# A change to a kernel

A Trainium2 kernel in raw Bass. Each change is traced through the code before it is run; then its result is given, and at the end why.

## The inputs

From the reference program:

~~~python
D_MODEL = 2048
BATCH = 1
SEQ = 256
DEPTH = 2
BLOCK_Q = 128
RMS_EPS = 1e-6
ROPE_THETA = 10000.0
MASK_VALUE = -1e30
DA_HEADS = 8
DA_QK_DIM = 128
DA_V_DIM = 2 * DA_QK_DIM
DA_WIDTH = DA_HEADS * DA_V_DIM
LAMBDA_STD = 0.1
SB_HEADS = 16
SB_HEAD_DIM = 128
SB_WIDTH = SB_HEADS * SB_HEAD_DIM
SEGMENT_SIZES = (
    2 * DA_HEADS * DA_QK_DIM,
    2 * DA_HEADS * DA_QK_DIM,
    DA_WIDTH,
    DA_WIDTH,
    SB_WIDTH,
    SB_WIDTH,
    SB_WIDTH,
    SB_WIDTH,
    D_MODEL,
    D_MODEL,
)
IN_COLS = sum(SEGMENT_SIZES)
N_META = 16
D_MIX = D_MODEL
CONV_W = D_MIX // 4
CONV_K = 31
HEAD_DIM = 64
N_HEADS = (D_MIX // 2) // HEAD_DIM
N_KV = 4
GROUP = N_HEADS // N_KV
ATT_W = N_HEADS * HEAD_DIM
KV_W = N_KV * HEAD_DIM
WINDOW = 128
BLOCK = 128
ROT_DIM = HEAD_DIM // 4
ROPE_THETA_2 = 500000.0
LRU_W = D_MIX // 4
LRU_HEADS = 8
LRU_HEAD_DIM = LRU_W // LRU_HEADS
LRU_CONV_K = 4
LRU_C = 8.0
IN_TOTAL = sum(IN_WIDTHS)
OUT_IN = CONV_W + ATT_W + LRU_W
LN_EPS = 1e-5
def setup_inputs(seed=0):
    out = dict(first_inputs(seed))
    for name, value in second_inputs(seed + 1).items():
        if name != "x":
            out[name + "_2"] = value
    return out
def setup_inputs(seed=0):
    import zlib
    import numpy as np
    out = dict(_drawn_inputs(seed))
    spreads = {}
    factors = {'norm_gain': 3.489,
     'qk_q_gain': 8.0,
     'qk_k_gain': 8.0,
     'lambda_k2': 7.725,
     'subln_gain': 8.0,
     'ln_in_g_2': 2.858,
     'conv_dw_b_2': 8.0,
     'conv_ln_g_2': 52.799,
     'conv_ln_b_2': 51.985,
     'conv_pw_b_2': 38.121,
     'attn_sinks_2': 45.672,
     'lru_conv_b_2': 8.0,
     'lru_ba_2': 200.0,
     'lru_bx_2': 64.0,
     'ln_in_b_2': 4.047}
    for name, (base, spread) in spreads.items():
        noise = np.random.default_rng([zlib.crc32(name.encode()), seed]).standard_normal(out[name].shape)
        drawn = base * np.exp(spread * noise) if base else spread * noise
        out[name] = __import__('jax').numpy.asarray(drawn.astype(out[name].dtype))
    for name, factor in factors.items():
        out[name] = (out[name] * factor).astype(out[name].dtype)
    return out
~~~

## The kernel

This version passes the check below. Parts that the changes do not touch are left out, as marked.

~~~python
from contextlib import ExitStack
import math
import numpy as np
import concourse.bass as bass
from concourse import mybir
F32 = mybir.dt.float32
F32R = mybir.dt.float32r
ACT = mybir.ActivationFunctionType
ALU = mybir.AluOpType
AX = mybir.AxisListType
P = 128
DEPTH = 2
D = 2048
SEQ = 256
KC = D // P
NT = SEQ // P
HALF = 1024
RING = 4
HALVES = D * 512 // P // HALF
HEADS = 16
UNITS1 = 2 * HEADS + 16 + 4
# ... lines 22 to 33 left out
TOK = META + SEQ
HD = 64
LN_EPS = 1e-5
CONV_K, LRU_K = 31, 4
ALPHA = (2.0 * DEPTH) ** 0.25
LRU_C = 8.0
UNITS2 = 14
U2 = DEPTH * UNITS1
# ... lines 42 to 51 left out
R2_LNG, R2_LNB, R2_PWB = R2_DWB + 4, R2_DWB + 8, R2_DWB + 12
# ... lines 53 to 56 left out
R2_POSTB = R2_POSTG + KC
# ... lines 58 to 63 left out
class Memory:
    def __init__(self, nc, ctx):
        self.nc, self.ctx = nc, ctx
        self.at = 16512
    def place(self, name, shape, dt=F32, at=None):
        size = -(-4 * int(np.prod(shape[1:])) // 64) * 64
        offset = self.at if at is None else at
        if at is None:
            self.at += size
        return self.nc.alloc_sbuf_tensor_at(name, list(shape), dt, offset=offset)
    def psum(self, name, shape):
        return self.ctx.enter_context(self.nc.psum_tensor(name, list(shape), F32))
    def sem(self, name):
        return self.ctx.enter_context(self.nc.semaphore(name))
    def sems(self, name, n):
        return [self.sem(f"{name}{i}") for i in range(n)]
def build_program(nc, weights, x_in, consts1, params1, kept1, rope1, meta_in, ln_in, consts2, params2,
                  mats2, out):
    with ExitStack() as ctx:
        mem = Memory(nc, ctx)
        sem, sems = mem.sem, mem.sems
        raw = mem.place("raw", [P, RING, HALF])
        w_hi = mem.place("w_hi", [P, RING, HALF], F32R)
# ... lines 87 to 89 left out
        raw_loaded = sems("raw_loaded", RING)
        hi_ready = sem("hi_ready")
        split_ready = sem("split_ready")
        split_free = sems("split_free", RING)
        acc_ready = sem("acc_ready")
# ... lines 95 to 138 left out
        qk_evac, qk_sq, qk_sum, rotating, qk_rs, qn_ready = (
            sem(n) for n in ("qk_evac", "qk_sq", "qk_sum", "rotating", "qk_rs", "qn_ready"))
        qkT_turned, qkT_copied, scored = sem("qkT_turned"), sem("qkT_copied"), sem("scored")
        maxed, probs, mixing, mixed, aT_turned, aT_copied = (
            sem(n) for n in ("maxed", "probs", "mixing", "mixed", "aT_turned", "aT_copied"))
        sp_steps, sp_ln, sp_sum, sp_ready, cumulated, w_arg, w_ready = (
            sem(n) for n in ("sp_steps", "sp_ln", "sp_sum", "sp_ready", "cumulated", "w_arg", "w_ready"))
        av_ready, o_sq, head_steps, o_rs, u_ready = (sem(n) for n in ("av_ready", "o_sq", "head_steps", "o_rs", "u_ready"))
        uT_turned, uT_hi, uT_lo = sem("uT_turned"), sem("uT_hi"), sem("uT_lo")
        vz_evac, z_tanh, z_half, z_ready = (sem(n) for n in ("vz_evac", "z_tanh", "z_half", "z_ready"))
        gate_tanh, gate_ready, ya_ready, yb_ready, y_ready = (
            sem(n) for n in ("gate_tanh", "gate_ready", "ya_ready", "yb_ready", "y_ready"))
        yT_turned, yT_hi, yT_lo, x_added = sem("yT_turned"), sem("yT_hi"), sem("yT_lo"), sem("x_added")
        mem.at = stack_base + 4 * NT * D
# ... lines 153 to 158 stand in the diff
        par2 = mem.place("par2", [P, R2_COLS])
        SS = mem.place("SS", [P, 2, S_COLS])
# ... lines 161 to 166 left out
        IG = mem.place("IG", [P, 4, TOK])
# ... lines 168 to 170 left out
        mem.at = stack_base
# ... lines 172 to 187 left out
        in_rstd, in_ready, turned2, f_ready = (sem("in_rstd"), sem("in_ready"), sem("turned2"), sem("f_ready"))
        f_hi, f_lo, par2_loaded, in2_loaded = (sem("f_hi"), sem("f_lo"), sem("par2_loaded"), sem("in2_loaded"))
        set2, prep, prep_exp, tile_ready = (sem("set2"), sem("prep"), sem("prep_exp"), sem("tile_ready"))
        tile_copied, tile_added, kv2_turned, k2_ready = (sem("tile_copied"), sem("tile_added"), sem("kv2_turned"), sem("k2_ready"))
        v2_copied, q_rotated, q_cos, q_ready = (sem("v2_copied"), sem("q_rotated"), sem("q_cos"), sem("q_ready"))
        scored2, attending, a_exp, p_turned = (sem("scored2"), sem("attending"), sem("a_exp"), sem("p_turned"))
        pt_copied, ptm_copied, o_ready, o_copied = (sem("pt_copied"), sem("ptm_copied"), sem("o_ready"), sem("o_copied"))
        silu_tanh, silu_ready, sigmoids, glu_ready = (sem("silu_tanh"), sem("silu_ready"), sem("sigmoids"), sem("glu_ready"))
        conv_dve, conv_pool, rconv, gate_ready2 = (sem("conv_dve"), sem("conv_pool"), sem("rconv"), sem("gate_ready2"))
        gate_min, gate_tanh2, ln_sums, ln_dve = (sem("gate_min"), sem("gate_tanh2"), sem("ln_sums"), sem("ln_dve"))
        ln_act, ln_pool, pw_ready, pw_gated = (sem("ln_act"), sem("ln_pool"), sem("pw_ready"), sem("pw_gated"))
        r_exp, r_abs, r_spl, a_tanh = (sem("r_exp"), sem("r_abs"), sem("r_spl"), sem("a_tanh"))
        i_x, u_sqrt, lru_dve, attn_out = (sem("i_x"), sem("u_sqrt"), sem("lru_dve"), sem("attn_out"))
# ... lines 201 to 207 stand in the diff
            if j == 0:
                return eng.tensor_scalar(o, x, par2[:, w:w + 1], par2[:, R2_DWB + ch:R2_DWB + ch + 1], ALU.mult, ALU.add)
            return eng.scalar_tensor_tensor(o[:, j:TOK], x[:, 0:TOK - j], par2[:, w:w + 1], o[:, j:TOK], ALU.mult, ALU.add)
        block = ctx.enter_context(nc.Block())
        n_halves = weights.shape[0]
# ... lines 213 to 241 left out
        def _(pool):
# ... lines 243 to 245 left out
            def scale(*operands):
                pool.sem_inc(scale_due, 1)
                return pool.tensor_scalar(*operands)
# ... lines 249 to 323 left out
            pool.wait_ge(x_added, 4 * DEPTH)
# ... lines 325 to 333 left out
            scale(var_in, ss_in, 1.0 / D, LN_EPS, ALU.mult, ALU.add).then_inc(in_var, 1)
            pool.wait_ge(in_var, 1)
# ... lines 336 to 341 stand in the diff
                done = [0]
                def chain(ins):
# ... lines 344 to 346 left out
                lam = par2[:, R2_LAM:R2_LAM + 4]
# ... lines 348 to 369 left out
            def cos_part(l, c):
                pool.wait_ge(tile_copied, 40 * l + 4 + c + 1)
                pool.wait_ge(q_ready, 2 * (8 * l + c))
                pool.tensor_tensor(Qc[:, :], PJ[:, 4 + c, :], cst2[:, E_COS:E_COS + TOK], ALU.mult).then_inc(q_cos, 1)
            def silu(l, k, n):
                x = PJ[:, 4 * k:4 * k + 4, :]
                pool.wait_ge(silu_tanh, 4 * l + n + 1)
# ... lines 377 to 401 stand in the diff
                pool.wait_ge(silu_ready, 4 * l + n)
                pool.tensor_tensor(g, g, PJ[:, 4 + 4 * a:8 + 4 * a, :], ALU.mult).then_inc(attn_out, 1)
            with pool.Fori(0, DEPTH) as l:
# ... lines 405 to 407 left out
                v, g = PJ[:, 4 * CVAL:4 * CVAL + 4, :], PJ[:, 4 * CGLU:4 * CGLU + 4, :]
                pool.wait_ge(tile_copied, 40 * l + 4 * CGLU + 4)
                scale(g, g, 0.5, 0.5, ALU.mult, ALU.add).then_inc(sigmoids, 1)
# ... lines 411 to 418 stand in the diff
                pool.wait_ge(gate_tanh2, 8 * (l + 1))
                scale(IG[:, :, :], IG[:, :, :], 0.5, 0.5, ALU.mult, ALU.add).then_inc(sigmoids, 1)
                RM, RT = PJ[:, 0:4, :], PJ[:, 4 * RX:4 * RX + 4, :]
# ... lines 422 to 425 left out
                pool.tensor_tensor(RM, RM, spl.unsqueeze(2).to_broadcast([P, 4, TOK]), ALU.mult).then_inc(r_spl, 1)
# ... lines 427 to 436 stand in the diff
                silu(l, CGATE, 2)
# ... lines 438 to 440 left out
                pool.wait_ge(post_dve, 23 * l + 1)
# ... lines 442 to 463 stand in the diff
                    act.wait_ge(hT_turned, 8 * l + f + 1)
                    for c in (2 * f, 2 * f + 1):
                        ins = act.activation(hT[0][:, c, :], work[:, f % 4, c % 2 * SEQ:(c % 2 + 1) * SEQ], ACT.Copy,
                                             scale=kept[:, c:c + 1])
                    ins.then_inc(hT_hi, 1)
            def evac_vz(m):
                u = first_unit(m, None) + 1
                act.wait_ge(acc_ready, u + 1)
                act.activation(VZ[:, :, :, :].rearrange("p t a n -> p t (a n)"), acc[:, 2:4, :], ACT.Copy).then_inc(vz_evac, 1)
                act.wait_ge(vz_evac, m["n"] + 1)
                act.activation(TZ[:, :, :], VZ[:, :, 1, :], ACT.Tanh, scale=0.5).then_inc(z_tanh, 1)
# ... lines 475 to 478 left out
            def copy_qkT(m):
                act.wait_ge(qkT_turned, m["n"] + 1)
                scale = 1.0 if m["kind"] == "DA" else P ** -0.5
# ... lines 482 to 492 left out
            def softplus(m):
# ... lines 494 to 499 left out
                act.activation(SM[:, :, :], SM[:, :, :], ACT.Ln, bias=1.0).then_inc(sp_ln, 1)
# ... lines 501 to 508 left out
            def u_hi(m):
                act.wait_ge(uT_turned, m["n"] + 1)
                dst = (uaT if m["kind"] == "DA" else ubT)[0]
                act.activation(dst[:, bass.ds(2 * m["i"], 2), :], work[:, 0, :].rearrange("p (c n) -> p c n", c=2), ACT.Copy)\
# ... lines 513 to 520 stand in the diff
                    copy_qkT(prev)
# ... lines 522 to 542 left out
            def y_hi(l, f):
                act.wait_ge(yT_turned, 8 * l + f + 1)
                act.activation(hT[0][:, 2 * f:2 * f + 2, :], work[:, f % 4, :].rearrange("p (c n) -> p c n", c=2), ACT.Copy)\
                    .then_inc(yT_hi, 1)
            with act.Fori(0, DEPTH) as l:
                layer_start(l)
                layer_steps(act, l, step)
                g0 = UNITS1 * l + 2 * HEADS
                split(g0 + 2, 0, 4)
                evac_gate(l, 0, 1)
                split(g0 + 2, 4, 16)
                with act.Fori(1, 4) as j:
                    split(g0 + 4 * j, 0, 12)
                    evac_gate(l, j, 0)
                    split(g0 + 4 * j, 12, 16)
# ... lines 558 to 566 stand in the diff
                act.activation(junk_in[n][0:rows_n, :], src, ACT.Square, accum_out=ss_in[0:rows_n, n:n + 1]).then_inc(in_ss, 1)
# ... lines 568 to 577 stand in the diff
                else:
                    act.activation(PJ[:, 4 * k + m, :], acc[:, m, 0:TOK], ACT.Copy).then_inc(tile_copied, 1)
# ... lines 580 to 586 stand in the diff
                act.wait_ge(attending, 15 * (8 * l + c) + 6)
                for n, (rows_n, lo, hi) in enumerate(((P, S1, S0), (P, S0, SMETA), (META, SMETA, S_COLS))):
                    for a in range(2):
                        s, q = SS[0:rows_n, a, lo:hi], 2 * n + a
                        act.activation(s, s, ACT.Exp, bias=neg_m2[0:rows_n, q:q + 1], accum_out=sum2[0:rows_n, q:q + 1])\
# ... lines 592 to 594 left out
            def copy_ptm(l, c):
                act.wait_ge(p_turned, 8 * l + c + 1)
                for a in range(2):
                    act.activation(PTm[:, a, :], work[0:META, 3 * a, 0:TOK], ACT.Copy).then_inc(ptm_copied, 1)
            def copy_o(l, c):
                act.wait_ge(o_ready, 8 * l + c + 1)
                act.activation(PJ[:, 4 + c, :], work[:, 0, 0:TOK], ACT.Copy).then_inc(o_copied, 1)
            def lru_gate(l, n):
                act.wait_ge(gate_ready2, 8 * l + n + 1)
# ... lines 604 to 611 stand in the diff
            RM, RT, CV = PJ[:, 0:4, :], PJ[:, 4 * RX:4 * RX + 4, :], PJ[:, 4 * CVAL:4 * CVAL + 4, :]
            co = PJ[:, 4 * CGLU:4 * CGLU + 4, :]
            def after(l, k, s):
                c = k - 2
                if s == 0:
# ... lines 617 to 620 left out
                    if k == 2:
# ... lines 622 to 628 stand in the diff
                    copy_tile(l, k - 1, 3)
# ... lines 630 to 642 left out
                if (k, s) == (8, 7):
                    act.wait_ge(ln_dve, 7 * l + 1)
                    act.wait_ge(silu_ready, 4 * l + 2)
                    act.activation(TT[:, :, :], co, ACT.Square).then_inc(ln_act, 1)
                    act.wait_ge(r_spl, 2 * (l + 1))
                    act.activation(RT, RM, ACT.Exp, scale=-1.0).then_inc(a_tanh, 1)
                    act.wait_ge(a_tanh, 2 * l + 1)
                    act.activation(RM, RM, ACT.Tanh).then_inc(a_tanh, 1)
                if (k, s) == (9, 1):
# ... lines 652 to 665 stand in the diff
                    act.activation(y2[0][:, :, :], PJ[:, 4 * RGATE:4 * RGATE + 4, :], ACT.Copy).then_inc(y2_hi, 1)
                if (k, s) == (10, 2):
                    silu(l, AG1, 3)
                    act.wait_ge(tile_ready, 56 * l + 40)
                    act.wait_ge(pw_gated, 4 * (l + 1))
                    for g, u in enumerate((CGATE, AG0, AG1)):
                        if g:
# ... lines 673 to 685 stand in the diff
                        act.wait_ge(post_dve, 23 * l + 2 + g)
# ... lines 687 to 697 stand in the diff
                    .then_inc(out_copied, 1)
        @block.vector
        def _(dve):
            def split(u, a, b):
                for s in range(a, b):
                    use = HALVES * u + s
                    dve.wait_ge(hi_ready, use + 1)
                    dve.tensor_tensor(w_lo[:, s % RING, :], raw[:, s % RING, :], w_hi[:, s % RING, :], ALU.subtract)\
                        .then_inc(split_ready, 1)
            def layer_start(l):
# ... lines 708 to 714 left out
                dve.tensor_scalar(neg_lam, lam_exp[:, 1:2], lam_exp[:, 0:1], kept[:, KC:KC + 1],
                                  ALU.subtract, ALU.subtract).then_inc(lam_ready, 1)
# ... lines 717 to 722 stand in the diff
                        ins = dve.scalar_tensor_tensor(
                            hT[1][:, c, :], work[:, f % 4, c % 2 * SEQ:(c % 2 + 1) * SEQ],
                            kept[:, c:c + 1], hT[0][:, c, :], ALU.mult, ALU.subtract)
# ... lines 726 to 778 left out
            def u_lo(m):
# ... lines 780 to 782 left out
                dve.tensor_tensor(lo[:, c, :], work[:, 0, :].rearrange("p (c n) -> p c n", c=2), hi[:, c, :], ALU.subtract)\
# ... lines 784 to 790 stand in the diff
                if prev:
# ... lines 792 to 824 left out
            with dve.Fori(0, DEPTH) as l:
                layer_start(l)
                layer_steps(dve, l, step)
                g0 = UNITS1 * l + 2 * HEADS
# ... lines 829 to 831 left out
                with dve.Fori(1, 4) as j:
                    split(g0 + 4 * j, 0, 4)
                    branch(l, j - 1, 1)
                    split(g0 + 4 * j, 4, 16)
                    split(g0 + 4 * j + 2, 0, 8)
                    split(g0 + 4 * j + 2, 8, 12)
                    branch(l, j, 0)
                    split(g0 + 4 * j + 2, 12, 16)
# ... lines 840 to 848 stand in the diff
                add_x(l, 1)
                split(g0 + 18, 4, 12)
                add_x(l, 2)
                split(g0 + 18, 12, 16)
                add_x(l, 3)
            dve.wait_ge(x_added, 4 * DEPTH)
# ... lines 855 to 860 left out
            for n, (src, r) in enumerate(groups):
# ... lines 862 to 864 left out
                dve.tensor_scalar(src, src, mean_in[0:r, n:n + 1], None, ALU.subtract).then_inc(in_center, 1)
            dve.wait_ge(in_rstd, 1)
# ... lines 867 to 872 stand in the diff
                                  ALU.mult, ALU.add).then_inc(f_ready, 1)
                if c:
                    dve.wait_ge(f_hi, c)
                    dve.tensor_tensor(h2[1][:, c - 1, :], F[:, c - 1, :], h2[0][:, c - 1, :], ALU.subtract).then_inc(f_lo, 1)
            dve.wait_ge(f_hi, KC)
            dve.tensor_tensor(h2[1][:, KC - 1, :], F[:, KC - 1, :], h2[0][:, KC - 1, :], ALU.subtract).then_inc(f_lo, 1)
# ... lines 879 to 895 left out
            def mask_scores(l, c):
                n = 8 * l + c + 1
                at = 15 * (8 * l + c)
# ... lines 899 to 914 left out
            def normalise(l, c):
                n = 8 * l + c + 1
                at = 15 * (8 * l + c)
                dve.wait_ge(a_exp, 7 * n)
                dve.tensor_tensor(sum2, sum2, esink, ALU.add).then_inc(attending, 1)
                dve.wait_ge(attending, at + 8)
                dve.reciprocal(rec2, sum2).then_inc(attending, 1)
                dve.wait_ge(attending, at + 9)
# ... lines 923 to 926 left out
            def copy_pt(l, c):
                dve.wait_ge(p_turned, 8 * l + c + 1)
# ... lines 929 to 935 stand in the diff
            def short_conv(l, ch):
                x = PJ[:, 4 * RX + ch, :]
                for j in range(LRU_K):
                    w = par2[:, R2_LRUW + LRU_K * ch + LRU_K - 1 - j:R2_LRUW + LRU_K * ch + LRU_K - j]
                    if j:
                        dve.wait_ge(rconv, 16 * l + 4 * ch + j)
# ... lines 942 to 958 left out
            co = PJ[:, 4 * CGLU:4 * CGLU + 4, :]
            def after(l, k, s):
# ... lines 961 to 972 left out
                if 0 <= c < 8:
# ... lines 974 to 978 left out
                        normalise(l, c)
# ... lines 980 to 989 stand in the diff
                    lru_min(l, LRU_EVAC.index((k, s)) // 2)
# ... lines 991 to 995 left out
                if (k, s) == (8, 7):
                    dve.wait_ge(ln_sums, 2 * l + 1)
                    m = work[:, 3, 0:TOK].unsqueeze(1).to_broadcast([P, 4, TOK])
                    dve.scalar_tensor_tensor(co, m, -4.0, co, ALU.mult, ALU.add).then_inc(ln_dve, 1)
# ... lines 1000 to 1030 left out
                if (k, s) == (10, 2):
                    for g, u in enumerate((CGATE, AG0, AG1)):
                        dve.wait_ge(y2_hi, 4 * l + g + 2)
                        dve.tensor_tensor(h2[1][:, 4 * g:4 * g + 4, :], PJ[:, 4 * u:4 * u + 4, :], h2[0][:, 4 * g:4 * g + 4, :],
                                          ALU.subtract).then_inc(y2_lo, 1)
            def add_tile(l, T, m, first=False):
                dve.wait_ge(tile_ready, 56 * l + 40 + T + 1)
# ... lines 1038 to 1040 left out
                if first:
                    dve.tensor_copy(fsum[:, :], f).then_inc(tile_added, 1)
                else:
                    dve.tensor_tensor(fsum[:, :], fsum[:, :], f, ALU.add).then_inc(tile_added, 1)
            with dve.Fori(0, DEPTH) as l:
# ... lines 1046 to 1056 stand in the diff
                    T = 4 * (k - 10)
                    split(u + k, 0, 1)
# ... lines 1059 to 1069 left out
                dve.tensor_copy(Qc[:, :], work[:, 0, 0:TOK]).then_inc(post_dve, 1)
                dve.wait_ge(post_dve, 23 * l + 1)
# ... lines 1072 to 1090 stand in the diff
        @block.tensor
        def _(pe):
            def product(u, stat, s, b):
                pe.wait_ge(split_ready, HALVES * u + s + 1)
                for kk in range(2):
                    kc = 2 * s + kk
                    for t in range(NT):
                        token = slice(t * P, t * P + P)
                        hi, lo = (w[:, s % RING, 512 * kk:512 * kk + 512] for w in (w_hi, w_lo))
                        o = acc[:, 2 * b + t, :]
# ... lines 1101 to 1114 stand in the diff
                for f in range(8):
                    if f >= 4:
# ... lines 1117 to 1217 left out
            with pe.Fori(0, DEPTH) as l:
                layer_start(l)
                layer_steps(pe, l, step)
                g0 = UNITS1 * l + 2 * HEADS
# ... lines 1222 to 1247 left out
            for c in range(KC):
                if c >= 4:
                    pe.wait_ge(f_ready, c - 3)
                feature = slice(c * P, c * P + P)
                pe.transpose(work[:, c % 4, 0:META], meta_rows[:, feature], ident2[0:META, 0:META])
                for t in range(NT):
# ... lines 1254 to 1261 stand in the diff
                    kc = 8 * hh + kk
# ... lines 1263 to 1274 stand in the diff
                return (y2[0][:, kc, :], y2[1][:, kc, :]) if kc < 4 else (h2[0][:, kc - 4, :], h2[1][:, kc - 4, :])
            def turn_keys(l, g):
                b, e, ch = 2 * (g % 2), g % 2, g // 2
                if g >= 2:
                    pe.wait_ge(k2_ready, 12 * l + 3 * (g - 1))
                pe.matmul(work[:, b, 0:TOK], cst2[:, E_SEL + P * e:E_SEL + P * e + P], PJ[:, ch, :], start=True, stop=True)
# ... lines 1281 to 1353 left out
            co = PJ[:, 4 * CGLU:4 * CGLU + 4, :]
# ... lines 1355 to 1364 left out
            def after(l, k, s):
# ... lines 1366 to 1378 left out
                if 0 <= c < 8:
# ... lines 1380 to 1385 left out
                    if s == 3:
                        if k == 7:
                            pe.wait_ge(gate_tanh2, 8 * l + 4)
                        if k == 9:
                            pe.wait_ge(ln_dve, 7 * l + 2)
# ... lines 1391 to 1395 left out
                if (k, s) == (8, 4):
                    pe.wait_ge(conv_dve, 2 * CONV_K * (l + 1))
                    pe.wait_ge(conv_pool, 2 * CONV_K * (l + 1))
# ... lines 1399 to 1408 stand in the diff
                u = U2 + UNITS2 * l
                for k in range(10):
                    for s in range(HALVES):
                        if s % 2 == 0:
                            if k:
# ... lines 1414 to 1420 stand in the diff
                        pe.wait_ge(tile_copied, 40 * l + 36 + s // 2 + 1)
                    if s == 0:
# ... lines 1423 to 1426 left out
                with pe.Fori(11, UNITS2) as k:
                    for s in range(HALVES):
                        if s % 2 == 0:
                            pe.wait_ge(tile_added, 2 * (KC * l + 4 * (k - 11) + s // 2) + 1)
                        tile_half(u + k, s // 2, s % 2, of_y)
                pe.wait_ge(tile_added, 2 * KC * (l + 1))
                pe.matmul(work[:, 0, 0:TOK], ones_d[:, :], fsum[:, :], start=True, stop=True).then_inc(post_sums, 1)
                for c in range(KC):
# ... lines 1435 to 1441 stand in the diff
                t, q = g // 4, g % 4
                for a in range(4):
                    ins = pe.transpose(work[:, g % 4, P * a:P * a + P], F[:, 4 * q + a, META + t * P:META + t * P + P], ident2)
# ... lines 1445 to 1477 left out
    for at, (full, diag) in ((C_SBKEEP, (1.0, keep)), (C_SBMASK, (0.0, np.where(keep > 0, 0.0, MASK)))):
# ... lines 1479 to 1482 left out
def stack1_rope():
# ... lines 1484 to 1488 left out
    scale = np.array([P ** -0.5, 1.0], np.float32)
# ... lines 1490 to 1510 left out
def stack2_weights(w_in, w_out):
    conv, att, kv, lru = 512, 1024, 256, 512
    at = np.cumsum([0, conv, conv, conv, att, kv, kv, att, lru, lru])
# ... lines 1514 to 1564 left out
    for at, w in ((M_WA, a["lru_wa_2"][l]), (M_WX, a["lru_wx_2"][l])):
# ... lines 1566 to 1569 left out
def kernel(**inputs):
# ... lines 1571 to 1573 left out
    weights = []
    for l in range(DEPTH):
        weights += stack1_weights(a["w_in"][l], a["w_branch_a"][l], a["w_branch_b"][l], a["w_out"][l])
# ... lines 1577 to 1583 stand in the diff
        "kept1": np.stack([stack1_kept(l, a) for l in range(DEPTH)]),
        "rope1": stack1_rope(),
        "meta_in": a["meta_tokens_2"],
        "ln_in": np.concatenate([by_feature(a["ln_in_g_2"]), by_feature(a["ln_in_b_2"])], axis=1),
# ... lines 1588 to 1600 left out
~~~

## The check

Each version is built for the chip and then run in the instruction-level simulator with its race detector on. The run must end, and the outputs must be finite and agree with the reference within bounds. A version can fail by a data race, a semaphore race, a deadlock, NaN or inf, wrong values, a read of memory that it has not written, or a refusal by the build. The simulator fills memory that was never written with NaN and refuses most reads of bytes that still belong to an earlier tile. The race detector takes semaphore waits and drains, with what follows from them, as order. Queue order serves between TensorE's matmuls and transposes, except in the row-tile case below; on another engine it does not order a compute instruction's write after an earlier compute instruction's read, whatever the distance. It also counts as data races, when nothing orders them, two engines on one PSUM bank and 32-partition quadrant, reads included; two matmuls from different row tiles of one tiling mode into one bank and quadrant; and two Pool instructions in which different Q7 cores both read or both write the same 16 partitions, the cores being counted from each operand's start partition. A wait on an engine's compute instruction covers its earlier compute instructions. Most reads of SBUF or PSUM bytes last written under another tensor's name are refused, padding included.

## Change 1, to the kernel above

~~~diff
--- before.py
+++ after.py
@@ -153,6 +153,7 @@
         F = mem.place("F", [P, KC, TOK])
         h2 = [mem.place(f"h2_{s}", [P, KC, TOK], F32R) for s in ("hi", "lo")]
         PJ = mem.place("PJ", [P, 40, TOK])
+        conv_tmp = mem.place("conv_tmp", [P, 4, TOK], at=mem.at)
         y2 = [mem.place(f"y2_{s}", [P, 4, TOK], F32R) for s in ("hi", "lo")]
         cst2 = mem.place("cst2", [P, E_COLS])
         mat2 = mem.place("mat2", [P, M_COLS])
@@ -201,7 +202,7 @@
         y2_hi, y2_lo, post_sums, post_dve = (sem("y2_hi"), sem("y2_lo"), sem("post_sums"), sem("post_dve"))
         post_sq, post_pool, out_copied, out_copied2 = (sem("post_sq"), sem("post_pool"), sem("out_copied"), sem("out_copied2"))
         out_stored = (sem("out_stored"))
-        norm_root = sem("norm_root")
+        norm_root, f_odd = sem("norm_root"), sem("f_odd")
         def conv_tap(eng, ch, j):
             x, o = PJ[:, 4 * CVAL + ch, :], PJ[:, 4 * CGLU + ch, :]
             w = R2_DW + CONV_K * ch + CONV_K - 1 - j
@@ -336,6 +337,7 @@
             pool.tensor_tensor(rstd_in, var_in, half2.to_broadcast([P, 3]), ALU.pow).then_inc(in_rstd, 1)
             def prepare(l):
                 pool.wait_ge(f_lo, KC * (l + 1))
+                pool.wait_ge(f_odd, KC // 2 * l)
                 pool.dma_start(par2[:, :], params2[bass.ds(l, 1), :, :].rearrange("a p n -> p (a n)")).then_inc(par2_loaded, 16)
                 pool.dma_start(mat2[:, :], mats2[bass.ds(l, 1), :, :].rearrange("a p n -> p (a n)")).then_inc(par2_loaded, 16)
                 pool.wait_ge(par2_loaded, 32 * (l + 1))
@@ -377,25 +379,24 @@
                 scale(TT[:, :, :], TT[:, :, :], 0.5, 0.5, ALU.mult, ALU.add).then_inc(sigmoids, 1)
                 pool.wait_ge(sigmoids, 7 * l + (2, 3, 6, 7)[n])
                 pool.tensor_tensor(x, x, TT[:, :, :], ALU.mult).then_inc(silu_ready, 1)
-            def conv_chunks(l):
-                pool.wait_ge(glu_ready, l + 1)
+            def conv_chunks(l, first, last):
                 x, o = PJ[:, 4 * CVAL + 2:4 * CVAL + 4, :], PJ[:, 4 * CGLU + 2:4 * CGLU + 4, :]
                 taps = par2[:, R2_DW + 2 * CONV_K:R2_DW + 4 * CONV_K].rearrange("p (a k) -> p a k", a=2)
                 bias = par2[:, R2_DWB + 2:R2_DWB + 4].unsqueeze(2).to_broadcast([P, 2, TOK])
                 n = 2 * CONV_K * l
-                for j in range(CONV_K + 1):
+                for j in range(first, last):
                     if j < CONV_K:
-                        tmp = IG[:, 2 * (j % 2):2 * (j % 2) + 2, j:TOK]
                         w = taps[:, :, CONV_K - 1 - j:CONV_K - j].to_broadcast([P, 2, TOK - j])
                         if j >= 2:
                             pool.wait_ge(conv_pool, n + 2 * j - 1)
-                        pool.tensor_tensor(tmp, x[:, :, 0:TOK - j], w, ALU.mult).then_inc(conv_pool, 1)
+                        pool.tensor_tensor(conv_tmp[:, 2 * (j % 2):2 * (j % 2) + 2, j:TOK], x[:, :, 0:TOK - j], w, ALU.mult)\
+                            .then_inc(conv_pool, 1)
                     if j:
                         i = j - 1
-                        tmp = IG[:, 2 * (i % 2):2 * (i % 2) + 2, i:TOK]
                         pool.wait_ge(conv_pool, n + 2 * j - 1)
                         before = o[:, :, i:TOK] if i else bias
-                        pool.tensor_tensor(o[:, :, i:TOK], tmp, before, ALU.add).then_inc(conv_pool, 1)
+                        pool.tensor_tensor(o[:, :, i:TOK], conv_tmp[:, 2 * (i % 2):2 * (i % 2) + 2, i:TOK], before, ALU.add)\
+                            .then_inc(conv_pool, 1)
             def attention_out(l, a, n):
                 pool.wait_ge(o_copied, 8 * l + 4 * (a + 1))
                 g = PJ[:, 4 * AG[a]:4 * AG[a] + 4, :]
@@ -411,8 +412,10 @@
                 pool.wait_ge(sigmoids, 7 * l + 1)
                 pool.tensor_tensor(v, v, g, ALU.mult).then_inc(glu_ready, 1)
                 cos_part(l, 5)
-                conv_chunks(l)
+                pool.wait_ge(glu_ready, l + 1)
+                conv_chunks(l, 0, 20)
                 cos_part(l, 6)
+                conv_chunks(l, 20, CONV_K + 1)
                 silu(l, RGATE, 0)
                 cos_part(l, 7)
                 silu(l, AG0, 1)
@@ -427,10 +430,7 @@
                 pool.wait_ge(sigmoids, 7 * l + 4)
                 pool.tensor_tensor(IG[:, :, :], IG[:, :, :], RC[:, :, :], ALU.mult).then_inc(i_x, 1)
                 co = PJ[:, 4 * CGLU:4 * CGLU + 4, :]
-                for a in range(4):
-                    pool.wait_ge(ln_dve, 7 * l + 4 + a)
-                    scale(co[:, a, :], co[:, a, :], par2[:, R2_LNB + a:R2_LNB + a + 1], None, ALU.add).then_inc(ln_pool, 1)
-                pool.wait_ge(ln_act, 2 * (l + 1))
+                pool.wait_ge(ln_act, 6 * (l + 1))
                 scale(TT[:, :, :], TT[:, :, :], 0.5, 0.5, ALU.mult, ALU.add).then_inc(sigmoids, 1)
                 pool.wait_ge(sigmoids, 7 * l + 5)
                 pool.tensor_tensor(co, co, TT[:, :, :], ALU.mult).then_inc(ln_pool, 1)
@@ -442,22 +442,36 @@
                 for g in range(4, 8):
                     f = F[:, 2 * g:2 * g + 2, :]
                     pool.tensor_tensor(f, f, Qc[:, :].unsqueeze(1).to_broadcast([P, 2, TOK]), ALU.subtract).then_inc(post_pool, 1)
-                for c in range(KC):
+                for c in range(0, KC, 2):
                     pool.wait_ge(post_dve, 23 * l + 7 + c + 1)
                     scale(F[:, c, :], PJ[:, c, :], par2[:, R2_POSTB + c:R2_POSTB + c + 1], None, ALU.add).then_inc(f_ready, 1)
         @block.scalar
         def _(act):
             def split(u, a, b):
                 for s in range(a, b):
-                    use = 2 * (u + s // HALVES) + s % HALVES // RING
-                    act.wait_ge(raw_loaded[s % RING], 16 * (use + 1))
-                    act.wait_ge(split_free[s % RING], use)
-                    act.activation(w_hi[:, s % RING, :], raw[:, s % RING, :], ACT.Copy).then_inc(hi_ready, 1)
+                    unit, slot, again = u + s // HALVES, s % RING, s % HALVES // RING
+                    act.wait_ge(raw_loaded[slot], 16 * (2 * unit + again + 1))
+                    if slot < RING - 1:
+                        act.wait_ge(split_free[slot], 2 * unit + again)
+                    elif again:
+                        act.wait_ge(split_free[slot], unit + 1)
+                    else:
+                        act.wait_ge(acc_ready, unit)
+                    act.activation(w_hi[:, slot, :], raw[:, slot, :], ACT.Copy).then_inc(hi_ready, 1)
+            def split2(l, k, s):
+                unit, slot, again = UNITS2 * l + k, s % RING, s // RING
+                act.wait_ge(raw_loaded[slot], 16 * (2 * unit + (again + 1 + 2 * U2)))
+                if s % 2 == 0:
+                    act.wait_ge(split_free[slot], 2 * unit + (again + 2 * U2))
+                else:
+                    act.wait_ge(tile_ready, 4 * UNITS2 * l + 4 * k + (s - 3) // 2)
+                act.activation(w_hi[:, slot, :], raw[:, slot, :], ACT.Copy).then_inc(hi_ready, 1)
             def layer_start(l):
                 act.wait_ge(x_loaded, 16)
                 act.wait_ge(x_added, 4 * l)
                 for t in range(NT):
                     act.activation(rows[:, t, :], X[:, t, :], ACT.Square, accum_out=ssx[:, t:t + 1]).then_inc(x_ss, 1)
+                split(UNITS1 * l, 0, RING)
                 act.wait_ge(lam_dots, 2 * (l + 1))
                 act.activation(lam_exp, lam_dot, ACT.Exp).then_inc(lam_exps, 1)
                 for f in range(8):
@@ -513,8 +527,8 @@
                     .then_inc(uT_hi, 1)
             def step(this, prev, tail=None):
                 u = first_unit(this, prev)
-                split(u, 0, 4)
                 if prev:
+                    split(u, 0, 4)
                     evac_vz(prev)
                 split(u, 4, 5)
                 if prev:
@@ -558,9 +572,12 @@
                     split(g0 + 4 * j + 2, 0, 4)
                     evac_gate(l, j, 1)
                     split(g0 + 4 * j + 2, 4, 16)
-                for f in range(8):
+                for f in range(6):
                     y_hi(l, f)
-                split(g0 + 16, 0, 16)
+                split(g0 + 16, 0, RING)
+                for f in (6, 7):
+                    y_hi(l, f)
+                split(g0 + 16, RING, 16)
                 split(g0 + 18, 0, 16)
             def square_in(n, src, rows_n):
                 act.wait_ge(in_center, n + 1)
@@ -568,10 +585,15 @@
             for n in range(NT):
                 square_in(n, X[:, n, :], P)
             square_in(2, meta_rows[:, :], META)
+            split(U2, 0, RING)
             for c in range(KC):
                 act.wait_ge(f_ready, c + 1)
                 act.activation(h2[0][:, c, :], F[:, c, :], ACT.Copy).then_inc(f_hi, 1)
             def copy_tile(l, k, m):
+                if k == 0:
+                    act.wait_ge(f_ready, KC // 2 * l + KC // 2 + m // 2 + 1)
+                if (k, m) == (1, 0):
+                    act.wait_ge(f_ready, KC // 2 * l + KC)
                 act.wait_ge(tile_ready, 56 * l + 4 * k + m + 1)
                 if k == CGLU:
                     act.activation(PJ[:, 4 * k + m, :], acc[:, m, 0:TOK], ACT.Tanh, scale=0.5).then_inc(tile_copied, 1)
@@ -580,7 +602,7 @@
             def silu(l, k, n):
                 act.wait_ge(tile_copied, 40 * l + 4 * k + 4)
                 if n == 3:
-                    act.wait_ge(ln_pool, 5 * (l + 1))
+                    act.wait_ge(ln_pool, l + 1)
                 act.wait_ge(silu_ready, 4 * l + n)
                 act.activation(TT[:, :, :], PJ[:, 4 * k:4 * k + 4, :], ACT.Tanh, scale=0.5).then_inc(silu_tanh, 1)
             def exps(l, c):
@@ -604,8 +626,6 @@
                 j, b = n // 2, n % 2
                 if b == 0:
                     act.wait_ge(gate_min, 4 * l + j + 1)
-                if n == 1:
-                    act.wait_ge(conv_pool, 2 * CONV_K * (l + 1))
                 dst = (PJ[:, 4 * RX + j, :], IG[:, j, :])[b]
                 act.activation(dst, work[:, 3, 0:TOK], ACT.Tanh, scale=0.5, bias=hb[:, 4 * b + j:4 * b + j + 1])\
                     .then_inc(gate_tanh2, 1)
@@ -622,7 +642,7 @@
                         act.wait_ge(kv2_turned, 5 * (l + 1))
                         act.activation(V2[:, 0:2, :], work[:, 0, :].rearrange("p (t n) -> p t n", t=2), ACT.Copy).then_inc(v2_copied, 1)
                         act.activation(V2[0:META, 2, :], work[0:META, 1, 0:256], ACT.Copy).then_inc(v2_copied, 1)
-                if (k, s) == (0, 3):
+                if (k, s) == (1, 5):
                     act.wait_ge(prep, PREP * l + 6)
                     act.activation(sp_t[1], sp_t[0], ACT.Exp, scale=-1.0).then_inc(prep_exp, 1)
                 if s == 2 and 1 <= k <= 10:
@@ -652,14 +672,18 @@
                     act.wait_ge(ln_dve, 7 * l + 2)
                     act.activation(rs2[:, :], rs2[:, :], ACT.Sqrt).then_inc(norm_root, 1)
                 if (k, s) == (9, 4):
-                    act.wait_ge(ln_pool, 5 * l + 4)
+                    act.wait_ge(ln_dve, 7 * (l + 1))
+                    for a in range(4):
+                        act.activation(co[:, a, :], co[:, a, :], ACT.Identity, bias=par2[:, R2_LNB + a:R2_LNB + a + 1])\
+                            .then_inc(ln_act, 1)
+                    act.wait_ge(ln_act, 6 * l + 5)
                     act.wait_ge(ln_sums, 2 * (l + 1))
                     act.activation(TT[:, :, :], co, ACT.Tanh, scale=0.5).then_inc(ln_act, 1)
                 if (k, s) == (9, 5):
                     act.wait_ge(lru_dve, 8 * l + 2)
                     act.activation(CV, CV, ACT.Sqrt).then_inc(u_sqrt, 1)
                 if (k, s) == (9, 7):
-                    act.wait_ge(ln_pool, 5 * (l + 1))
+                    act.wait_ge(ln_pool, l + 1)
                     silu(l, CGATE, 2)
                 if (k, s) == (10, 1):
                     act.wait_ge(lru_dve, 8 * (l + 1))
@@ -673,13 +697,14 @@
                             act.wait_ge(attn_out, 2 * l + g)
                         act.activation(h2[0][:, 4 * g:4 * g + 4, :], PJ[:, 4 * u:4 * u + 4, :], ACT.Copy).then_inc(y2_hi, 1)
             with act.Fori(0, DEPTH) as l:
-                u = U2 + UNITS2 * l
                 for k in range(11):
                     for s in range(HALVES):
-                        split(u + k, s, s + 1)
+                        if k or s >= RING:
+                            split2(l, k, s)
                         after(l, k, s)
                 with act.Fori(11, UNITS2) as k:
-                    split(u + k, 0, HALVES)
+                    for s in range(HALVES):
+                        split2(l, k, s)
                 for g in range(8):
                     f = F[:, 2 * g:2 * g + 2, :]
                     if g < 4:
@@ -687,11 +712,16 @@
                     else:
                         act.wait_ge(post_pool, 4 * l + g - 3)
                     act.activation(PJ[:, 2 * g:2 * g + 2, :], f, ACT.Square).then_inc(post_sq, 1)
+                for s in range(RING):
+                    split2(l, UNITS2, s)
                 act.wait_ge(post_dve, 23 * l + 6)
                 act.activation(rs2[:, :], rs2[:, :], ACT.Sqrt).then_inc(norm_root, 1)
                 for c in range(KC):
-                    act.wait_ge(f_ready, KC * (l + 1) + c + 1)
-                    act.activation(h2[0][:, c, :], F[:, c, :], ACT.Copy).then_inc(f_hi, 1)
+                    act.wait_ge(post_dve, 23 * l + 7 + c + 1)
+                    bias = par2[:, R2_POSTB + c:R2_POSTB + c + 1]
+                    act.activation(h2[0][:, c, :], PJ[:, c, :], ACT.Identity, bias=bias).then_inc(f_hi, 1)
+                    if c % 2:
+                        act.activation(F[:, c, :], PJ[:, c, :], ACT.Identity, bias=bias).then_inc(f_odd, 1)
             for g in range(0, 8, 2):
                 act.wait_ge(turned2, KC + g + 1)
                 act.activation(out_rows[:, g // 4, 512 * (g % 4):512 * (g % 4) + 512], work[:, g % 4, :], ACT.Copy)\
@@ -717,6 +747,7 @@
                 dve.wait_ge(x_rstd, l + 1)
                 for t in range(NT):
                     dve.tensor_scalar(rows[:, t, :], X[:, t, :], rstdx[:, t:t + 1], None, ALU.mult).then_inc(xn_ready, 1)
+                split(UNITS1 * l, 0, RING)
                 for f in range(8):
                     dve.wait_ge(hT_hi, 8 * l + f + 1)
                     for c in (2 * f, 2 * f + 1):
@@ -784,7 +815,7 @@
                     .then_inc(uT_lo, 1)
             def step(this, prev):
                 u = first_unit(this, prev)
-                split(u, 0, 6)
+                split(u, 0 if prev else RING, 6)
                 if prev and prev["kind"] == "DA":
                     mask_scores(prev)
                 split(u, 6, 8)
@@ -840,9 +871,10 @@
                 for f in range(6):
                     y_lo(l, f)
                 branch(l, 3, 1)
+                split(g0 + 16, 0, RING)
                 for f in (6, 7):
                     y_lo(l, f)
-                split(g0 + 16, 0, 12)
+                split(g0 + 16, RING, 12)
                 add_x(l, 0)
                 split(g0 + 16, 12, 16)
                 split(g0 + 18, 0, 4)
@@ -867,6 +899,7 @@
             dve.wait_ge(in_center, 3)
             for n, (src, r) in enumerate(groups):
                 dve.tensor_scalar(src, src, rstd_in[0:r, n:n + 1], None, ALU.mult).then_inc(in_ready, 1)
+            split(U2, 0, RING)
             for c in range(KC):
                 dve.wait_ge(turned2, c + 1)
                 dve.tensor_scalar(F[:, c, :], work[:, c % 4, 0:TOK], gin[:, c:c + 1], gin[:, KC + c:KC + c + 1],
@@ -929,7 +962,7 @@
                 dve.tensor_copy(PT[:, :, :], work[:, 1:3, 0:384]).then_inc(pt_copied, 1)
             def conv_taps(l, a, b):
                 for j in range(a, min(b, CONV_K)):
-                    for ch in (0, 1):
+                    for ch in range(2):
                         if j:
                             dve.wait_ge(conv_dve, 2 * CONV_K * l + 2 * j + ch - 1)
                         conv_tap(dve, ch, j).then_inc(conv_dve, 1)
@@ -980,10 +1013,10 @@
                     if s == 6:
                         copy_pt(l, c)
                 slot = HALVES * (k - 5) + s - 4
-                if 0 <= slot < 16:
+                if 0 <= slot < 21:
                     if slot == 0:
                         dve.wait_ge(glu_ready, l + 1)
-                    conv_taps(l, 2 * slot, 2 * slot + 2)
+                    conv_taps(l, 3 * slot // 2, 3 * (slot + 1) // 2)
                 if k == 6 and 3 <= s < 7:
                     short_conv(l, s - 3)
                 if (k, s) in LRU_EVAC and LRU_EVAC.index((k, s)) % 2 == 0:
@@ -1046,11 +1079,15 @@
                 u = U2 + UNITS2 * l
                 for k in range(10):
                     for s in range(HALVES):
-                        split(u + k, s, s + 1)
+                        if k or s >= RING:
+                            split(u + k, s, s + 1)
                         after(l, k, s)
                 for s in range(HALVES):
                     split(u + 10, s, s + 1)
                     after(l, 10, s)
+                    if s == 4:
+                        dve.wait_ge(f_ready, KC // 2 * l + KC)
+                        dve.wait_ge(f_odd, KC // 2 * l)
                     if s in (4, 6):
                         add_tile(l, (s - 4) // 2, (s - 4) // 2, first=s == 4)
                 with dve.Fori(11, UNITS2) as k:
@@ -1072,19 +1109,21 @@
                 for g in range(4):
                     f = F[:, 2 * g:2 * g + 2, :]
                     dve.tensor_tensor(f, f, Qc[:, :].unsqueeze(1).to_broadcast([P, 2, TOK]), ALU.subtract).then_inc(post_dve, 1)
+                split(u + UNITS2, 0, RING)
                 dve.wait_ge(post_sums, 2 * (l + 1))
                 dve.tensor_scalar(rs2[:, :], work[:, 1, 0:TOK], LN_EPS, None, ALU.add).then_inc(post_dve, 1)
                 dve.wait_ge(norm_root, 2 * (l + 1))
                 dve.reciprocal(rs2[:, :], rs2[:, :]).then_inc(post_dve, 1)
                 dve.wait_ge(post_dve, 23 * l + 7)
                 dve.wait_ge(post_pool, 4 * (l + 1))
-                for c in range(KC + 2):
+                for c in range(KC + 1):
                     if c < KC:
                         dve.scalar_tensor_tensor(PJ[:, c, :], F[:, c, :], par2[:, R2_POSTG + c:R2_POSTG + c + 1], rs2[:, :],
                                                  ALU.mult, ALU.mult).then_inc(post_dve, 1)
-                    if c >= 2:
-                        dve.wait_ge(f_hi, KC * (l + 1) + c - 1)
-                        dve.tensor_tensor(h2[1][:, c - 2, :], F[:, c - 2, :], h2[0][:, c - 2, :], ALU.subtract).then_inc(f_lo, 1)
+                    if c >= 1:
+                        dve.wait_ge(f_hi, KC * (l + 1) + c)
+                        dve.scalar_tensor_tensor(h2[1][:, c - 1, :], PJ[:, c - 1, :], par2[:, R2_POSTB + c - 1:R2_POSTB + c],
+                                                 h2[0][:, c - 1, :], ALU.add, ALU.subtract).then_inc(f_lo, 1)
             for g in range(1, 8, 2):
                 dve.wait_ge(turned2, KC + g + 1)
                 dve.tensor_copy(out_rows[:, g // 4, 512 * (g % 4):512 * (g % 4) + 512], work[:, g % 4, :]).then_inc(out_copied2, 1)
@@ -1101,14 +1140,10 @@
                         pe.matmul(o, stat[0][:, kc, token], hi, start=(kc == 0), stop=False)
                         pe.matmul(o, stat[0][:, kc, token], lo, start=False, stop=False)
                         ins = pe.matmul(o, stat[1][:, kc, token], hi, start=False, stop=(kc == KC - 1))
-                ins.then_inc(split_free[s % RING], 1)
-            def unit_done():
-                pe.drain().then_inc(acc_ready, 1)
+                ins.then_inc(acc_ready if s == HALVES - 1 else split_free[s % RING], 1)
             def halves(u, stat, a, b):
                 for s in range(a, b):
                     product(u + s // HALVES, stat, s % HALVES, s // HALVES)
-                    if s % HALVES == HALVES - 1:
-                        unit_done()
             def layer_start(l):
                 pe.wait_ge(cst_loaded, 16)
                 pe.wait_ge(xn_ready, 2 * (l + 1))
@@ -1254,8 +1289,7 @@
                     o = META + t * P
                     ins = pe.transpose(work[:, c % 4, o:o + P], X[:, t, feature], ident2)
                 ins.then_inc(turned2, 1)
-            pe.wait_ge(f_lo, KC)
-            def tile_half(u, m, hh, stat):
+            def tile_half(u, m, hh, stat, parts_made=None):
                 s = 2 * m + hh
                 pe.wait_ge(split_ready, HALVES * u + s + 1)
                 for kk in range(8):
@@ -1263,12 +1297,12 @@
                     hi, lo = (w[:, s % RING, P * kk:P * kk + P] for w in (w_hi, w_lo))
                     x_hi, x_lo = stat(kc)
                     o = acc[:, m, 0:TOK]
+                    if parts_made is not None:
+                        pe.wait_ge(f_lo, parts_made + kc + 1)
                     pe.matmul(o, hi, x_hi, start=(kc == 0), stop=False)
                     pe.matmul(o, hi, x_lo, start=False, stop=False)
                     ins = pe.matmul(o, lo, x_hi, start=False, stop=(kc == KC - 1))
-                ins.then_inc(split_free[s % RING], 1)
-                if hh:
-                    pe.drain().then_inc(tile_ready, 1)
+                ins.then_inc(tile_ready if hh else split_free[s % RING], 1)
             def of_h(kc):
                 return h2[0][:, kc, :], h2[1][:, kc, :]
             def of_y(kc):
@@ -1399,10 +1433,10 @@
                     pe.wait_ge(ptm_copied, 2 * (8 * l + 7))
                     feature_sum(co).then_inc(ln_sums, 1)
                 if (k, s) == (9, 0):
-                    pe.wait_ge(ln_act, 2 * l + 1)
+                    pe.wait_ge(ln_act, 6 * l + 1)
                     feature_sum(TT).then_inc(ln_sums, 1)
                 if (k, s) == (9, 7):
-                    pe.wait_ge(ln_pool, 5 * (l + 1))
+                    pe.wait_ge(ln_pool, l + 1)
                     pe.wait_ge(o_copied, 8 * (l + 1))
                     pointwise(l)
             with pe.Fori(0, DEPTH) as l:
@@ -1414,7 +1448,7 @@
                                 pe.wait_ge(tile_copied, 40 * l + 4 * (k - 1) + s // 2 + 1)
                             else:
                                 pe.wait_ge(tile_added, 2 * KC * l)
-                        tile_half(u + k, s // 2, s % 2, of_h)
+                        tile_half(u + k, s // 2, s % 2, of_h, KC * l if (k, s // 2) == (0, 0) else None)
                         after(l, k, s)
                 for s in range(HALVES):
                     if s % 2 == 0:
@@ -1435,7 +1469,8 @@
                     pe.wait_ge(post_sq, 8 * l + c // 2 + 1)
                     ins = pe.matmul(work[:, 1, 0:TOK], ones_d[:, :], PJ[:, c, :], start=(c == 0), stop=(c == KC - 1))
                 ins.then_inc(post_sums, 1)
-                pe.wait_ge(f_lo, KC * (l + 2))
+            pe.wait_ge(f_ready, KC + KC // 2 * DEPTH)
+            pe.wait_ge(f_odd, KC // 2 * DEPTH)
             for g in range(8):
                 if g >= 4:
                     pe.wait_ge(out_copied2 if g % 2 else out_copied, (g - 4) // 2 + 1)
@@ -1577,7 +1612,7 @@
     for l in range(DEPTH):
         weights += stack2_weights(a["w_in_2"][l], a["w_out_2"][l])
     arrays = {
-        "weights": np.concatenate(weights),
+        "weights": np.concatenate(weights + [np.zeros((RING, P, HALF), np.float32)]),
         "x_in": a["x"][0],
         "consts1": stack1_consts(),
         "params1": np.stack([stack1_params(l, a) for l in range(DEPTH)]),
~~~

### Trace

1. Hunks in order.
 - `conv_tmp` [P,4,TOK] at `mem.at`, unadvanced, so it overlays `y2_hi`. New semaphore `f_odd`.
 - `prepare`: adds a wait on `f_odd` ≥ 8l.
 - `conv_chunks`: split into taps 0–19 and 20–31, temporary moved from `IG` to `conv_tmp`.
 - LN bias on `co` moves from Pool to ACT: `ln_act` 6 per layer, `ln_pool` 1.
 - Final bias: Pool writes even `F` (`f_ready`, 8 per layer), ACT writes odd `F` (`f_odd`) and `h2[0]` from `PJ`, DVE forms `h2[1]` from `PJ`.
 - Splits: slot reuse counted by `acc_ready`/`tile_ready`; drains removed; four halves prefetched at layer starts.
 - `copy_tile`: `f_ready` waits. `lru_gate` loses its `conv_pool` wait. `prep_exp` moves to (1,5).
 - DVE: taps over 21 slots; `f_ready`/`f_odd` waits at (10,4).
 - PE: `f_lo` waited per kc. Weights gain RING zero halves.

2. Does slot counting hold in stack 1? HALVES = 8. Slots 0–2 are released twice per unit, slot 3 once (s=3), and s=7 raises `acc_ready`. ACT for s=7 waits `split_free[3] >= unit+1`, for s=3 `acc_ready >= unit`. At unit 0 that is 0, at unit 52 it is 52, at U2=104 it is 104. The totals match, and DVE's `w_lo` write follows through `hi_ready`.

3. Stack 2: `tile_ready >= 56l+4k+(s-3)//2`. s=1 gives 4k-1, tile 2 of the previous unit (its s=5, slot 1). s=3 gives 4k (s=7). s=5 gives 4k+1 and s=7 gives 4k+2. Even s keeps two releases per unit on slots 0 and 2, hence 2·unit+again+208. With k=14, s=1 asks 55 and s=3 asks 56, both reached by layer end. The l=1 prefetch uses the four zero halves. The loader's lines are left out.

4. Do removed drains lose completion? The increment sits on the last matmul; the Trainium skill's PSUM page says engine-attached updates fire on completion, and matmuls complete in program order. Closed.

5. Can the prefetches deadlock? ACT's layer-start split needs only earlier PE work and loads; DVE's split follows `xn_ready`, needing ACT's squares and `lam_exps`. ACT passes its split before `lam_exp` without needing DVE's current layer. At g0+16, both engines split 0–3 before y parts 6,7, and PE needs both before its first release. No cycle appears.

6. `conv_chunks`: after taps 0–19 the count is 1+2·19 = 39. At j=20 the multiply waits n+39, then the add waits n+39, which is met. The end is 62 = 2·31. The temporary is written j:TOK and read j:TOK under its own name. `y2_hi` is written whole before PE reads it, after ACT waited on `ln_pool`, which follows Pool's taps. The next layer's `conv_tmp` write follows `glu_ready`, hence PE's new tiles. Closed. `IG` no longer holds taps, so the dropped wait has nothing left to guard there; earlier readers are covered by `lru_dve` and `ln_pool`.

7. DVE taps: slot 20 runs tap 30 only (30 to 31), at (8,0); PE asks at (8,4). `ln_act`: one square, four biases, one tanh; waits 6l+1, 6l+5, 6(l+1) agree. `ln_dve` 7(l+1) precedes the in-place write.

8. Final stage: `post_dve` per layer is 1+4+2+16 = 23. ACT waits 23l+7+c+1, so `PJ` is written and DVE's read of `F[:, c]` is done. DVE's `h2[1]` for c-1 waits `f_hi` KC(l+1)+c. The bias operands are legal [P,1] scalars.

9. Who still reads `PJ` when the next layer overwrites it? Pool's even chunks: `copy_tile(1,0,m)` waits 17, 17, 18, 18 and (1,0) waits 24, so Pool is covered. ACT's own odd reads through c=13 lie before its last `f_hi`, reached through PE's `f_lo` wait. The c=15 `F` write is covered by `prep` at (1,5) after Pool's `f_odd` wait, before chunk 15 is overwritten.

10. `F` before `add_tile`: DVE waits `f_ready` 8l+16 and `f_odd` 8l. Before the final transposes PE waits 32 and 16. Closed.

11. Now `par2`. `prepare(1)` waits `f_lo` 32 and `f_odd` 8, then starts `pool.dma_start(par2[:, :], ...)`, overwriting every column. Readers of `R2_POSTB` in layer 0: DVE's subtract (covered by `f_lo`), ACT's biases (last one covered by `f_odd`), and Pool's `scale(F[:, c, :], PJ[:, c, :], par2[...])` for c = 0…14.

12. Does anything order those Pool reads before the DMA write? In the old code `f_lo` needed `f_hi`, which needed ACT's `f_ready` wait, hence Pool's scale. In the new code `f_hi` and `f_odd` come after ACT's wait on `post_dve`, and `f_lo` follows `f_hi`; none depends on `f_ready`. The first `f_ready` waits of layer 1 are ACT's, in `copy_tile`, and gate no Pool step printed before the DMA.

13. Could queue order serve? Pool's scale is an earlier instruction of the queue that issues the DMA, but the check's queue order is that between TensorE's matmuls and transposes, and a write after Pool's earlier compute read needs a wait or an explicit drain. Pool's code honours this elsewhere: `conv_pool` is waited before its own temporary is reused. The `scale_due` increment precedes the scale, so it signals no completion. Lines 405–407, around the call of `prepare`, are left out; a Pool wait there on something after the scales, or a drain, would be an escape, and none is printed.

14. Weighing: counts, aliasing and value arithmetic hold. The exposed place is the `par2` reload at layer 1 against Pool's own bias reads, from c=14 back, whose ordering chain disappeared with ACT's `f_ready` wait. The detector is expected to report a data race there; the doubt is how it treats a DMA started from the reading engine.

Verdict before the run: it fails with a data race (chance of passing: 40 in 100).

### Result

The version failed with a data race.

~~~text
RaceCondition: Single-core race (core 0)
WRITE(par2_90) without proper synchronization with prior op READ(par2_90) which is Pool instruction #468, but this WRITE is only synchronized with Pool instructions through #467. The current op is SDMA packets on SWDGE queue 0 (qPoolDynamic) engines 0,1,2,3,4,5,6,7,8,9,10,11,12,13,14,15 (#15 on engine 0).
Prior Instruction I-948 :  PL TensorScalarPtr out=[dt.float32@F_81_set:[[4352, 128], [1, 272]]] in=[dt.float32@PJ_84_set:[[10880, 128], [1, 272]], dt.float32@par2_90_set+188:[[220, 128], [1, 1]]] op0=AluOpType.add reverse0=False op1=AluOpType.bypass reverse1=False apply_transpose=False is_tensor_scalar_addr=False is_scalar_tensor_tensor=False is_tensor_tensor_scan=False negate_second_output=False  update:S[f_ready]++1
Current Instruction I-441 :  PL DMACopy out=[dt.float32@par2_90_set:[[220, 128], [1, 220]], R64[Pool_bcreg0_lo:Pool_bcreg0_hi]] in=[dt.float32@params2_set:R[Pool_tmp_439][[220, 128], [1, 220]], R64[Pool_bcreg0_lo:Pool_bcreg0_hi]] queue=qPoolDynamic mode=Copy oob_is_err=True cce_op=AluOpType.bypass single_packet=False ant_dge_precooked=False  update:S[par2_loaded]+=16
~~~

## Trying a fix

Steps 11 to 13 found it: the READ of par2_90 is Pool's TensorScalarPtr #468, the even-chunk bias scale raising f_ready; the WRITE is prepare's par2 DMA, synchronized only through #467. prepare must wait for all earlier f_ready increments.

~~~diff
--- before.py
+++ after.py
@@ -339,4 +339,5 @@
                 pool.wait_ge(f_lo, KC * (l + 1))
                 pool.wait_ge(f_odd, KC // 2 * l)
+                pool.wait_ge(f_ready, KC + KC // 2 * l)
                 pool.dma_start(par2[:, :], params2[bass.ds(l, 1), :, :].rearrange("a p n -> p (a n)")).then_inc(par2_loaded, 16)
                 pool.dma_start(mat2[:, :], mats2[bass.ds(l, 1), :, :].rearrange("a p n -> p (a n)")).then_inc(par2_loaded, 16)
~~~

f_ready stands at 16 after the input stage and 24 after layer 0, so the wait asks 16, then 24: exactly Pool's last bias read, already issued, hence no deadlock. Later increments follow the wait in Pool's order. No space is added. The remaining risk is a second fault hidden behind this one in layer 1 or the output stage, whose out_rows placement is left out and whose f_lo wait is gone. Chance of passing: 84 in 100.

The patched version passed the check.

The run confirms that one wait on `f_ready` before the reload removes the race, and that neither layer 1 nor the output stage hides a second fault in the simulator; the patched version was not run on a chip. The patch cures the fault. It gives up the overlap of the reloads with the last scales; `mats2` need not have waited for them. A wait on `f_ready` for `KC + KC // 2 * (l + 1)` after Pool's `for c in range(0, KC, 2):` loop would serve too; there `l` is the layer just finished, so the patch's own count would be too low.

## Why change 1 failed

The deciding rule is the check's: queue order on Pool does not order a write after an earlier compute instruction's read. Before the change, ACT's `act.wait_ge(f_ready, KC * (l + 1) + c + 1)` stood between Pool's scales and `f_hi`, so Pool's `f_lo` wait covered them. The Trainium skill's GPSIMD page says consecutive Pool instructions are no barrier between cores, so that page gives no ground for relying on the order on a chip.

The trace in hindsight. Steps 11 to 13 decided it, and they hold. Step 1's "taps 0–19 and 20–31" is loose, since `CONV_K` is 31: the last tap is 30, and the pass j = 31 only adds it. Recounted: `post_dve` 1+4+2+16 = 23, `conv_pool` 39 after taps 0–19 and 62 at the end, `tile_ready` 55 and 56 at k = 14, `f_ready` 17, 17, 18, 18 and 24.

Step 13 hung on the left-out lines around the call of `prepare`; the message shows that no sufficient wait lay there. Step 14's doubt about a DMA started from the reading engine is settled: it is checked like any other write. Pool's subtractions stayed covered through DVE's `post_pool` wait, and the uncovered reads begin at the c = 0 scale: the message prints `F` and `PJ` without an offset and counts Pool as synchronized through the instruction before. That is within the range that the trace named. The patched version passed, which bears out step 14's view that counts, aliasing and value arithmetic hold.

To carry over. When a consumer's wait moves from one producer's semaphore to another's, list every later overwrite that relied on the old chain, including reloads by DMA of parameters the old producer reads, and check that each is still ordered after those reads, by a wait of its own, by an explicit drain, or through a chain of waits.
